# A change to a kernel

A Trainium2 kernel in raw Bass. Each change is traced through the code before it is run; then its result is given, and at the end why.

## The inputs

From the reference program:

~~~python
D_MODEL = 2048
BATCH = 1
SEQ = 256
DEPTH = 1
CHUNK = 64
EPS = 1e-6
SSM_EXPAND = 2
D_INNER = SSM_EXPAND * D_MODEL
SSM_HEAD_DIM = 64
SSM_HEADS = D_INNER // SSM_HEAD_DIM
SSM_GROUPS = 8
SSM_HPG = SSM_HEADS // SSM_GROUPS
SSM_STATE = 128
SSM_CONV = 4
CONV_DIM = D_INNER + 2 * SSM_GROUPS * SSM_STATE
ATTN_HEAD_DIM = 128
ATTN_Q_HEADS = 16
ATTN_KV_HEADS = 4
ATTN_QPK = ATTN_Q_HEADS // ATTN_KV_HEADS
ATTN_SCALE = ATTN_HEAD_DIM ** -0.5
IDX_HEADS = 16
IDX_HEAD_DIM = 64
IDX_SCALE = (IDX_HEAD_DIM ** -0.5) * (IDX_HEADS ** -0.5)
TOPK_MAX = 256
Q_BLOCK = 128
N_BRANCHES = 2
D_FF = 2 * D_MODEL
FFN_CONV = 3
IN_SPLITS = (D_INNER, CONV_DIM, SSM_HEADS,
             ATTN_Q_HEADS * ATTN_HEAD_DIM, ATTN_KV_HEADS * ATTN_HEAD_DIM, ATTN_KV_HEADS * ATTN_HEAD_DIM,
             IDX_HEADS * IDX_HEAD_DIM, IDX_HEAD_DIM, IDX_HEADS,
             N_BRANCHES * D_MODEL)
D_IN_PROJ = sum(IN_SPLITS)
kernel_name = "hybrid_ssd_dsa_gated_sandwich"
def setup_inputs(seed: int = 0) -> dict:
    key = jax.random.key(seed)
    ks = jax.random.split(key, 24)
    f32 = jnp.float32
    nrm = lambda k, shape, fan_in: jax.random.normal(k, shape, f32) * (fan_in ** -0.5)
    gain = lambda k: 1.0 + 0.02 * jax.random.normal(k, (DEPTH, D_MODEL), f32)
    dt0 = jnp.exp(jax.random.uniform(ks[9], (DEPTH, SSM_HEADS), f32) * (math.log(0.1) - math.log(0.001)) + math.log(0.001))
    dt_bias = dt0 + jnp.log(-jnp.expm1(-dt0))
    a_log = jnp.log(jax.random.uniform(ks[10], (DEPTH, SSM_HEADS), f32, 1.0, 16.0))
    return {
        "x": jax.random.normal(ks[0], (BATCH, SEQ, D_MODEL), f32),
        "norm_mix_pre": gain(ks[1]),
        "norm_mix_post": gain(ks[2]),
        "norm_ffn_pre": gain(ks[3]),
        "norm_ffn_post": gain(ks[4]),
        "w_in": nrm(ks[5], (DEPTH, D_MODEL, D_IN_PROJ), D_MODEL),
        "b_gate": 0.01 * jax.random.normal(ks[6], (DEPTH, N_BRANCHES * D_MODEL), f32),
        "conv_xbc_w": nrm(ks[7], (DEPTH, SSM_CONV, CONV_DIM), SSM_CONV),
        "conv_xbc_b": 0.01 * jax.random.normal(ks[8], (DEPTH, CONV_DIM), f32),
        "dt_bias": dt_bias,
        "a_log": a_log,
        "d_skip": 1.0 + 0.02 * jax.random.normal(ks[11], (DEPTH, SSM_HEADS), f32),
        "ssm_norm": 1.0 + 0.02 * jax.random.normal(ks[12], (DEPTH, D_INNER), f32),
        "w_ssm_out": nrm(ks[13], (DEPTH, D_INNER, D_MODEL), D_INNER),
        "w_attn_out": nrm(ks[14], (DEPTH, ATTN_Q_HEADS * ATTN_HEAD_DIM, D_MODEL), ATTN_Q_HEADS * ATTN_HEAD_DIM),
        "w_mix_out": nrm(ks[15], (DEPTH, D_MODEL, D_MODEL), D_MODEL),
        "w_up": nrm(ks[16], (DEPTH, D_MODEL, 2 * D_FF), D_MODEL),
        "conv_ffn_w": nrm(ks[17], (DEPTH, FFN_CONV, 2 * D_FF), FFN_CONV),
        "conv_ffn_b": 0.01 * jax.random.normal(ks[18], (DEPTH, 2 * D_FF), f32),
        "w_down": nrm(ks[19], (DEPTH, D_FF, D_MODEL), D_FF),
    }
def setup_inputs(seed=0):
    import zlib
    import numpy as np
    out = dict(_drawn_inputs(seed))
    spreads = {}
    factors = {'norm_mix_post': 3.354,
     'norm_ffn_pre': 3.55,
     'norm_ffn_post': 4.975,
     'b_gate': 8.0,
     'conv_xbc_b': 5.074,
     'd_skip': 5.215,
     'ssm_norm': 3.513,
     'conv_ffn_b': 7.095}
    for name, (base, spread) in spreads.items():
        noise = np.random.default_rng([zlib.crc32(name.encode()), seed]).standard_normal(out[name].shape)
        drawn = base * np.exp(spread * noise) if base else spread * noise
        out[name] = __import__('jax').numpy.asarray(drawn.astype(out[name].dtype))
    for name, factor in factors.items():
        out[name] = (out[name] * factor).astype(out[name].dtype)
    return out
~~~

## The kernel

This version passes the check below. Parts that the changes do not touch are left out, as marked.

~~~python
from contextlib import ExitStack
import concourse.bass as bass
from concourse import mybir
F32 = mybir.dt.float32
F32R = mybir.dt.float32r
BF16 = mybir.dt.bfloat16
ALU = mybir.AluOpType
ACT = mybir.ActivationFunctionType
AXIS = mybir.AxisListType
P = 128
T = 256
D = 2048
KT = D // P
# ... lines 14 to 45 left out
HALF, TILE = {}, {}
_h = _t = 0
for _name, _halves, _tiles in (("Q", 136, 32), ("S", 320, 80), ("G", 128, 16), ("O", 192, 16), ("M", 64, 8),
                               ("U", 256, 64), ("D", 128, 8)):
    HALF[_name], TILE[_name] = _h, _t
# ... lines 51 to 53 left out
V_HALVES, V_TILES = 16, 3
UNCOPIED = V_TILES + 32
IDX_BANK = (5, 6, 7, 4)
LEAD = 3
# ... lines 58 to 71 left out
WIDE = 512
V_WIDE = WIDE + IDXH
KD_BANK = 5
BY_T, LAST_SPLITS = 8, HALF["D"] + 64 - 4
H2_TURNS = [range(6)] + [(2 * j + 4, 2 * j + 5) for j in range(1, 6)] + [(), ()]
class Links:
# ... lines 78 to 85 left out
    def enter(self, i, first, per):
        self.start, self.per, self.shift = self.n, per, (i - first) * per
# ... lines 88 to 90 left out
def build(nc, x, norm_mix_pre, norm_mix_post, norm_ffn_pre, norm_ffn_post, w_in, b_gate, conv_xbc_w,
# ... lines 92 to 94 left out
    with ctx:
# ... lines 96 to 108 left out
        RH, RY, RO, RG = 0, 32 * K, 96 * K, 128 * K
# ... lines 110 to 120 left out
        stat, at = place("stat", [P, 3, 16], F32, at)
        mt_b, _ = place("mt_b", [P, 2, 3 * P], F32, at)
        both, _ = place("both", [P, 2, WIDE], F32, at)
# ... lines 124 to 133 left out
        h_s, _ = place("h_s", [P, KT, 2 * T], F32R, RH)
# ... lines 135 to 142 left out
        out_t, _ = place("out_t", [P, 2, D], F32, RO)
# ... lines 144 to 146 left out
        gate, _ = place("gate", [P, 2, 2 * D], F32, RG)
        gained, _ = place("gained", [P, 2, D], F32, RG)
        x2, _ = place("x2", [P, 2, D], F32, RG + 16 * K)
# ... lines 150 to 155 left out
        x_rows, at = place("x_rows", [P, 2, D], F32, RY + 32 * K)
        x_again, at = place("x_again", [P, 2, D], F32, RY)
        mix_gain, at = place("mix_gain", [P, D], F32, at)
        mix_junk, at = place("mix_junk", [P, WIDE], F32, at)
        diag2, _ = place("diag2", [P, 2, P], F32, at)
        ffn_gain, at = place("ffn_gain", [P, D], F32, RH + 16 * K)
# ... lines 162 to 204 left out
        bank = [ctx.enter_context(nc.psum_tensor(f"bank{b}", [P, 512], F32)) for b in range(8)]
# ... lines 206 to 208 left out
        hi_done, lo_done, half_used = sem("hi_done"), sem("lo_done"), sem("half_used")
        main_out, tile_out = sem("main_out"), sem("tile_out")
# ... lines 211 to 238 left out
        front_done, g_scaled, x2_pool, rb_mm, rb_out, u_scaled = (sem(n) for n in (
            "front_done", "g_scaled", "x2_pool", "rb_mm", "rb_out", "u_scaled"))
# ... lines 241 to 257 left out
        def _(sp):
# ... lines 259 to 309 left out
            with sp.Fori(0, QH // 2) as i:
                for m in range(4):
                    plain(win, m, i * 256 + Q0, i * 4 + (u + m), m)
            u = HALF["S"] // 2
            with sp.Fori(0, GROUPS) as i:
# ... lines 315 to 319 left out
            u = HALF["G"] // 2
            with sp.Fori(0, GROUPS) as i:
                for m in range(8):
                    wide(win, m, i * WIDE + GATE0, i * 8 + (u + m), m % 4)
            u = HALF["O"] // 2
            with sp.Fori(0, 4) as i:
# ... lines 326 to 329 left out
            u = HALF["M"] // 2
            with sp.Fori(0, 4) as i:
                for m in range(8):
                    wide(wmix, m, i * WIDE, i * 8 + (u + m), m % 4)
            u = HALF["U"] // 2
            with sp.Fori(0, 32) as i:
                for m in range(4):
                    two(wup, m, i, i * 4 + (u + m), m)
            u = HALF["D"] // 2
            with sp.Fori(0, 4) as i:
# ... lines 340 to 348 left out
        def _(pool):
# ... lines 350 to 355 left out
            pool.memset(stat[:, 0, 0:8], 0.0)
# ... lines 357 to 373 left out
            for name, a in rows.items():
                src = rows_of(a)
                r0, n = PAR[name], src.shape[0]
                for b in range(r0 // P, (r0 + n - 1) // P + 1):
                    lo, hi = max(r0, b * P), min(r0 + n, b * P + P)
                    pool.dma_start(par_rows[lo - b * P:hi - b * P, b, :], src[lo - r0:hi - r0, :]).then_inc(par_in, 16)
                    loads += 1
            assert loads == PAR_LOADS, loads
            pool.wait_ge(tile_out, V_TILES + 1)
# ... lines 383 to 411 left out
            pool.wait_ge(tile_out, 18)
            stage_attention(0)
            stage_ssd(0)
            with pool.Fori(1, GROUPS) as i:
# ... lines 416 to 424 left out
            with pool.Fori(0, GROUPS) as i:
                pool.wait_ge(tile_out, i * 2 + TILE["G"])
# ... lines 427 to 434 left out
            for n in range(4):
                s, rows = n // 2, slice(64 * (n % 2), 64 * (n % 2) + 64)
                pool.wait_ge(half_used, HALF["M"] - 16 + 6 * n)
                pool.dma_start(x_again[rows, s, :], x_view[rows, s, :]).then_inc(x_again_in, 16)
            pool.wait_ge(half_used, HALF["M"] + 6)
            pool.dma_start(mix_gain[:], norm_mix_post.rearrange("a d -> (a d)").partition_broadcast(P)).then_inc(gain_in[0], 16)
            pool.wait_ge(half_used, HALF["U"])
            pool.dma_start(ffn_gain[:], norm_ffn_post.rearrange("a d -> (a d)").partition_broadcast(P)).then_inc(gain_in[1], 16)
            pool.wait_ge(x_again_in, 64)
            pool.wait_ge(tile_out, TILE["M"] + 8)
            pool.wait_ge(inverted, 1)
            for n, (q, t) in enumerate(((1, 1), (3, 0), (3, 1))):
# ... lines 447 to 449 left out
                else:
                    link(pool.tensor_scalar(gained[:, t, at], gained[:, t, at], stat[:, 0, 12 + t:13 + t], None, ALU.mult))
                    linked()
                pool.tensor_tensor(x2[:, t, at], gained[:, t, at], x_again[:, t, at], ALU.add).then_inc(x2_pool, 1)
            pool.wait_ge(rb_out, 1)
            with pool.Fori(0, 16) as i:
                for k in range(2):
                    for t in range(2):
                        pool.wait_ge(tile_out, i * 4 + (TILE["U"] + 2 * k + t + 1))
# ... lines 459 to 461 left out
        def _(act):
# ... lines 463 to 467 left out
            def split(i, per, c):
                slot, m = (c // 2) % 4, c % 2
                first = isinstance(i, int) and isinstance(c, int) and i == 0 and c < 2
                if first and c == 0:
                    act.wait_ge(raw_first, 16)
                elif m == 0 or first:
                    act.wait_ge(raw_in[slot], i * (LOADS * 2 * per) + 16 * (LOADS * (c // 8 + 1) - (1 if slot == 0 else 0)))
                last = isinstance(i, int) and i == 1 and c >= LAST_SPLITS
                if not last and (not isinstance(i, int) or i * per + c >= 4):
                    act.wait_ge(half_used, i * per + (c - 3))
                if last:
                    act.activation(last_hi[:, c % 4, :], raw[:, slot, 2 * m:2 * m + 2, :].rearrange("p k c -> p (k c)"),
                                   ACT.Copy).then_inc(hi_done, 1)
                elif isinstance(i, int) and c < V_HALVES:
                    act.activation(v_hi[:, c % 4, 0:WIDE], raw[:, slot, 2 * m:2 * m + 2, :].rearrange("p k c -> p (k c)"), ACT.Copy)
                    if c % 4 == 0:
                        act.wait_ge(idx_in[c // 4], 16)
                    act.activation(v_hi[:, c % 4, WIDE:V_WIDE], idx_raw[:, c, :], ACT.Copy).then_inc(hi_done, 1)
                elif isinstance(i, int) and c < V_HALVES + 8:
                    act.activation(w_hi[:, c % 4, :, 0:P], raw[:, slot, 2 * m:2 * m + 2, 0:P], ACT.Copy).then_inc(hi_done, 1)
                else:
                    act.activation(w_hi[:, c % 4, :, :], raw[:, slot, 2 * m:2 * m + 2, :], ACT.Copy).then_inc(hi_done, 1)
            def main_copy(i, halves, tiles, h, n, b):
                act.wait_ge(half_used, i * halves + (h + 1))
                if not isinstance(i, int) or i * tiles + n >= 2:
                    act.wait_ge(tile_out, i * tiles + (n - 1))
                act.activation(tmp[:, n % 2, :], bank[b][:, 0:T], ACT.Copy).then_inc(main_out, 1)
# ... lines 495 to 503 left out
            for kt in range(4):
                h_hi_of(kt)
                if kt < 3:
                    split(0, 0, kt)
            def x_square(q):
# ... lines 509 to 513 left out
                act.activation(junk[:, 0, 0:WIDE], x_rows[:, 0, X_CHUNK * q:X_CHUNK * q + X_CHUNK], ACT.Square,
                               accum_out=stat[:, 0, 2 * q:2 * q + 1]).then_inc(x_sq, 1)
            def normed_hi_of(kt):
                act.wait_ge(normed, kt + 1)
                act.activation(h_s[:, kt, 0:T], yn[:, kt % 2, :], ACT.Copy).then_inc(normed_hi, 1)
            for j in range(V_HALVES):
                split(0, 0, j + LEAD)
# ... lines 521 to 524 left out
                if j == 13:
                    act.wait_ge(x_sums, 1)
                    act.activation(stat[:, 0, 14:16], stat[:, 0, 8:10], ACT.Sqrt, scale=1.0 / D,
                                   bias=eps[:, 0:1]).then_inc(x_rms, 1)
            for p in range(1, 8):
                for j in range(8):
                    split(0, 0, 8 * p + 8 + j + LEAD)
# ... lines 532 to 563 left out
            with act.Fori(0, 4) as i:
                for j in range(16):
                    split(i, 16, 72 + j + LEAD)
                    if j % 8 == 1:
                        act.wait_ge(normed, i * 2 + (8 + j // 8 + 1))
                        act.activation(h_s[:, bass.ds(i * 2 + (8 + j // 8), 1), 0:T].rearrange("p a t -> p (a t)"),
# ... lines 570 to 574 left out
            H, N = HALF["S"], TILE["S"]
            def attention_exp(i, a):
                act.wait_ge(lg_done, i * 2 + (a + 1))
                act.activation(prob[:, a, 0:P], prob[:, a, 0:P], ACT.Exp, bias=stats[:, a, 2:3], accum_out=stats[:, a, 4:5])
                act.activation(prob[:, a, P:3 * P], prob[:, a, P:3 * P], ACT.Exp, bias=stats[:, a, 3:4],
                               accum_out=stats[:, a, 5:6]).then_inc(exp_done, 1)
# ... lines 581 to 588 left out
            def first_tap(i, k, tile):
                for t in range(2):
                    act.wait_ge(tile_out, i * 10 + (N + 2 * k + t + 1))
# ... lines 592 to 597 left out
            def z_tanh(i, k):
                for t in range(2):
                    act.wait_ge(tile_out, i * 10 + (N + 2 * k + t + 1))
# ... lines 601 to 611 left out
            with act.Fori(0, GROUPS) as i:
                for j in range(40):
                    split(i, 40, H + j + LEAD)
# ... lines 615 to 646 left out
            H, N = HALF["G"], TILE["G"]
            with act.Fori(0, GROUPS) as i:
                for j in range(16):
                    split(i, 16, H + j + LEAD)
                    if j < 4:
# ... lines 652 to 655 left out
                        act.activation(sq[:, j % 2, :], tile_of(y_raw, i * 4 + j), ACT.Square).then_inc(sq_done, 1)
# ... lines 657 to 666 left out
                        act.activation(dst, yn[:, (j + 1) % 2, :], ACT.Copy).then_inc(yn_hi, 1)
            H, N = HALF["O"], TILE["O"]
            def merged_hi(c):
                for n in range(4):
                    kt = c * 4 + n
                    act.wait_ge(m_mm, c * 4 + (n + 1))
                    dst = h_s[:, kt, 0:T] if isinstance(c, int) else (
                        h_s[:, bass.ds(kt, 1), 0:T].rearrange("p a t -> p (a t)"))
                    act.activation(dst, bank[4 + n][:, 0:T], ACT.Copy, scale=0.5).then_inc(m_hi, 1)
            def branch_turn(i, before):
                for j in range(48):
                    split(i, 48, H + j + LEAD)
                    if before is not None and j == 7:
                        merged_hi(before)
                    if j in (2, 4, 6, 8):
                        t, b = (j // 2 - 1) % 2, (j - 2) // 4
                        at = gate[:, t, bass.ds(i * WIDE + D * b, WIDE)]
                        act.activation(at, at, ACT.Tanh, scale=0.5).then_inc(gate_tanh, 1)
            act.wait_ge(tile_out, N)
            branch_turn(0, None)
            with act.Fori(1, 4) as i:
                branch_turn(i, i - 1)
            H, N = HALF["M"], TILE["M"]
            def wide_sq(i, per, h, n, k, use, junk, roots=False):
                for t in range(2):
                    q = i * 4 + (2 * k + t)
                    if t == 0:
                        act.wait_ge(front_done, i * 2 + (2 * (use // 2) * 2 + k + 1))
                    else:
                        act.wait_ge(half_used, i * per + (h + 1))
                    act.wait_ge(main_out, i * 4 + (n - UNCOPIED + 2 * k + t))
                    dst = stat[:, use, q:q + 1] if isinstance(q, int) else stat[:, use, bass.ds(q, 1)]
                    act.activation(junk[:], bank[2 * k + t][:], ACT.Square, accum_out=dst).then_inc(main_out, 1)
                    if roots:
                        root_of(use, t)
            def root_of(use, t):
                act.wait_ge(summed, use + t + 1)
                act.activation(stat[:, use, 10 + t:11 + t], stat[:, use, 8 + t:9 + t], ACT.Sqrt, scale=1.0 / D,
                               bias=eps[:, 0:1]).then_inc(rooted, 1)
            def root(use):
                act.wait_ge(summed, use + 1)
                act.activation(stat[:, use, 10:12], stat[:, use, 8:10], ACT.Sqrt, scale=1.0 / D,
                               bias=eps[:, 0:1]).then_inc(rooted, 1)
# ... lines 710 to 728 stand in the diff
            def x2_square(n):
                q, t = (n // 2 + 1) % 4, n % 2
                if (q, t) in ((1, 1), (3, 0), (3, 1)):
                    act.wait_ge(x2_pool, 1 if q == 1 else 2 + t)
                else:
                    act.wait_ge(x2_done, (4 + t, 1, 2 + t)[q])
                if n:
                    act.wait_ge(x2_sq, n)
                act.activation(mix_junk[:], x2[:, t, WIDE * q:WIDE * q + WIDE], ACT.Square,
                               accum_out=stat[:, 1, 2 * q + t:2 * q + t + 1]).then_inc(x2_sq, 1)
            def h2_hi_of(kt):
                act.wait_ge(h2_mm, kt + 1)
                act.activation(o_s[:, kt, 0:T], bank[4 + kt % 4][:, 0:T], ACT.Copy,
                               scale=col("ffn_pre", kt)).then_inc(h2_hi, 1)
            H, N = HALF["U"], TILE["U"]
            def ffn_first(f, k):
                for t in range(2):
                    act.wait_ge(u_scaled, f * 2 + (t + 1))
                    act.activation(fcc[:, t, :], fpad[:, k, t, 2:2 + T], ACT.Identity,
                                   scale=col("ffn_w", f + (2 * 64 + 32 * t)), bias=col("ffn_b", f + 32 * t)).then_inc(f_first, 1)
            def ffn_gelu(f):
                act.wait_ge(f_taps, f * 2 + 1)
                act.activation(fg[:], fcc[:, 0, :], ACT.Gelu_apprx_tanh).then_inc(f_gelu, 1)
            def ffn_hi(f):
                act.wait_ge(f_act, f + 1)
                dst = y_s[:, f, 0:T] if isinstance(f, int) else y_s[:, bass.ds(f, 1), 0:T].rearrange("p a t -> p (a t)")
                act.activation(dst, fa[:], ACT.Copy).then_inc(f_hi, 1)
            def ffn_turn(i, turn):
                for k in range(2):
                    f = i * 2 + (k - 1)
                    for j in range(8):
                        if turn == 0 and k == 0:
                            for kt in H2_TURNS[j]:
                                h2_hi_of(kt)
                        split(i, 16, H + 8 * k + j + LEAD)
                        if turn == 0:
                            if 6 <= 8 * k + j < 14:
                                x2_square(8 * k + j - 6)
                            if (k, j) == (1, 6):
                                root(1)
                        elif turn == 1 and k == 0:
                            if j == 0:
                                act.wait_ge(rb_mm, 1)
                                act.activation(rstd[:], bank[4][:, 0:T], ACT.Copy).then_inc(rb_out, 1)
# ... lines 773 to 794 left out
            with act.Fori(2, 16) as i:
                ffn_turn(i, 2)
            H, N = HALF["D"], TILE["D"]
            def down_turn(i, last):
                for k in range(2):
                    for j in range(32):
                        if not last or 32 * k + j + LEAD < 64:
                            split(i, 64, H + 32 * k + j + LEAD)
# ... lines 803 to 810 left out
                    wide_sq(i, 64, H + 32 * k + 31, N, k, 2, ffn_junk, last and k == 1)
            with act.Fori(0, 1) as i:
# ... lines 813 to 815 left out
        def _(dve):
            links = Links(dve, dve_link)
            link, linked = links.link, links.linked
            def lo(i, per, c):
                dve.wait_ge(hi_done, i * per + (c + 1))
                of_raw = raw[:, (c // 2) % 4, 2 * (c % 2):2 * (c % 2) + 2, :]
                if isinstance(i, int) and i == 1 and c >= LAST_SPLITS:
                    dve.tensor_tensor(last_lo[:, c % 4, :], of_raw.rearrange("p k c -> p (k c)"),
                                      last_hi[:, c % 4, :].bitcast(F32), ALU.subtract).then_inc(lo_done, 1)
                elif isinstance(i, int) and c < V_HALVES:
                    dve.tensor_tensor(v_lo[:, c % 4, 0:WIDE], of_raw.rearrange("p k c -> p (k c)"),
                                      v_hi[:, c % 4, 0:WIDE].bitcast(F32), ALU.subtract)
                    dve.tensor_tensor(v_lo[:, c % 4, WIDE:V_WIDE], idx_raw[:, c, :], v_hi[:, c % 4, WIDE:V_WIDE].bitcast(F32),
                                      ALU.subtract).then_inc(lo_done, 1)
                elif isinstance(i, int) and c < V_HALVES + 8:
                    dve.tensor_tensor(w_lo[:, c % 4, :, 0:P], of_raw[:, :, 0:P], w_hi[:, c % 4, :, 0:P].bitcast(F32),
                                      ALU.subtract).then_inc(lo_done, 1)
                else:
                    dve.tensor_tensor(w_lo[:, c % 4, :, :], of_raw, w_hi[:, c % 4, :, :].bitcast(F32),
                                      ALU.subtract).then_inc(lo_done, 1)
            def evac(i, per, n, b, dst, skip=V_TILES):
                dve.wait_ge(main_out, i * per + (n - skip + 1))
                dve.tensor_tensor(dst, bank[b][:, T:2 * T], tmp[:, n % 2, :], ALU.add).then_inc(tile_out, 1)
# ... lines 839 to 842 left out
            def x_square(q):
# ... lines 844 to 849 left out
                link(dve.tensor_tensor_reduce(out=junk[:, 1, 0:WIDE], in0=at, in1=at, scale=1.0, scalar=0.0, op0=ALU.mult,
                                              op1=ALU.add, accum_out=stat[:, 0, 2 * q + 1:2 * q + 2]))
# ... lines 852 to 859 left out
            def normed_lo_of(kt, y):
                part = (lambda c: h_s[:, kt, c:c + T]) if isinstance(kt, int) else (
                    lambda c: h_s[:, bass.ds(kt, 1), c:c + T].rearrange("p a t -> p (a t)"))
                dve.wait_ge(normed_hi, kt + 1)
                dve.tensor_tensor(part(T), yn[:, y, :], part(0).bitcast(F32), ALU.subtract).then_inc(normed_split, 1)
            def evac_normed(i, per, n, b, dsts):
                marks = []
                for t in range(2):
                    dve.wait_ge(main_out, i * per + (n + t - V_TILES + 1))
                    marks.append(link(dve.tensor_tensor(dsts[t], bank[b + t][:, T:2 * T], tmp[:, (n + t) % 2, :], ALU.add)))
                for t in range(2):
                    linked(marks[t])
                    dve.tensor_tensor(dsts[t], dsts[t], rstd[:], ALU.mult).then_inc(tile_out, 1)
            dve.wait_ge(consts, 1)
            dve.wait_ge(mix_out, 1)
            for kt in range(4):
                h_lo_of(kt)
                if kt < 3:
                    lo(0, 0, kt)
# ... lines 879 to 898 left out
            for j in range(V_HALVES):
                lo(0, 0, j + LEAD)
# ... lines 901 to 904 left out
                if j == 12:
                    linked()
                    dve.wait_ge(x_sq, 4)
                    dve.tensor_reduce(stat[:, 0, 8:10], stat[:, 0, 0:8].rearrange("p (n t) -> p t n", t=2), AXIS.X,
                                      ALU.add).then_inc(x_sums, 1)
                if j == 14:
                    dve.wait_ge(x_rms, 1)
                    dve.reciprocal(stat[:, 0, 10:12], stat[:, 0, 14:16]).then_inc(x_inv, 1)
            dve.wait_ge(x_inv, 1)
            for t in range(2):
                dve.tensor_scalar(diag1[:, t, :], ident[:], stat[:, 0, 10 + t:11 + t], None, ALU.mult).then_inc(diag1_done, 1)
            dve.wait_ge(half_used, V_HALVES)
            for t in range(2):
                root = stat[:, 0, 10 + t:11 + t]
                for k in range(2):
                    ins = dve.tensor_scalar(v_tok[:, 2 * k:2 * k + 2, P * t:P * t + P],
                                            bank[2 * t + k][:, 0:T].rearrange("p (k d) -> p k d", k=2), root, None, ALU.mult)
                    if (t, k) == (1, 0):
                        ins.then_inc(tile_out, 1)
                dve.tensor_scalar(dw_tok[:, t, 64:64 + IDXH], bank[2 * t + 1][:, T:T + IDXH], root, root, ALU.mult,
                                  ALU.mult).then_inc(tile_out, 1)
            for p in range(1, 8):
                for j in range(8):
# ... lines 928 to 931 left out
                    lo(0, 0, 8 * p + 8 + j + LEAD)
# ... lines 933 to 973 left out
                if p == 1:
                    dve.wait_ge(main_out, 1)
                    link(dve.tensor_tensor(dt_w[:], bank[KD_BANK][:, T:2 * T], tmp[:, V_TILES % 2, :], ALU.add))
                    linked()
                    dve.tensor_tensor(dt_w[:], dt_w[:], rstd[:], ALU.mult).then_inc(tile_out, 1)
# ... lines 979 to 985 left out
            with dve.Fori(0, 4) as i:
                links.enter(i, 0, 14)
                for j in range(16):
# ... lines 989 to 993 left out
                    lo(i, 16, 72 + j + LEAD)
# ... lines 995 to 1011 left out
            H, N = HALF["S"], TILE["S"]
            def attention_logits(i, a):
                for n, (c0, c1) in enumerate(((0, P), (P, 3 * P))):
                    last = dve.tensor_tensor_reduce(out=prob[:, a, c0:c1], in0=of_head[a][:, c0:c1], in1=score[:, c0:c1],
                                                    scale=ATTN_SCALE, scalar=TAKEN, op0=ALU.add, op1=ALU.max,
                                                    accum_out=stats[:, a, n:n + 1])
# ... lines 1018 to 1090 left out
            with dve.Fori(0, GROUPS) as i:
                links.enter(i, 0, 16)
                for j in range(40):
                    if j == 2:
                        dve.wait_ge(misc_ready, i * MISC_S + (MISC_Q + 2))
                    lo(i, 40, H + j + LEAD)
# ... lines 1097 to 1138 left out
            H, N = HALF["G"], TILE["G"]
# ... lines 1140 to 1142 left out
            def gate_out(i, k):
                dve.wait_ge(half_used, i * 32 + (H + 16 * k + 16))
                dve.wait_ge(bias_in, i * 32 + (16 * k + 16))
                for t in range(2):
                    dve.tensor_tensor(gate[:, t, bass.ds(i * (2 * WIDE) + WIDE * k, WIDE)], bank[2 * k + t][:], gate_bias[:],
                                      ALU.add).then_inc(tile_out, 1)
            with dve.Fori(0, GROUPS // 2) as i:
                links.enter(i, 0, 2)
                for k in range(2):
                    for j in range(16):
                        lo(i, 32, H + 16 * k + j + LEAD)
# ... lines 1154 to 1172 left out
            H, N = HALF["O"], TILE["O"]
            def gated_branch(i, b):
                dve.wait_ge(half_used, i * 48 + (H + 32 + 16 * b))
                for t in range(2):
                    g = gate[:, t, bass.ds(i * WIDE + D * b, WIDE)]
                    dve.wait_ge(gate_tanh, i * 4 + (2 * b + t + 1))
                    dve.scalar_tensor_tensor(out=g, in0=g, scalar=1.0, in1=bank[2 * b + t][:], op0=ALU.add,
                                             op1=ALU.mult).then_inc(tile_out, 1)
            def merge(i):
                for t in range(2):
                    dve.wait_ge(tile_out, i * 4 + (N + 3 + t))
                    dve.tensor_tensor(both[:, t, :], gate[:, t, bass.ds(i * WIDE, WIDE)],
                                      gate[:, t, bass.ds(i * WIDE + D, WIDE)], ALU.add).then_inc(merged, 1)
            def merged_lo(c):
                for n in range(4):
                    kt = c * 4 + n
                    part = (lambda at: h_s[:, kt, at:at + T]) if isinstance(c, int) else (
                        lambda at: h_s[:, bass.ds(kt, 1), at:at + T].rearrange("p a t -> p (a t)"))
                    dve.wait_ge(m_hi, c * 4 + (n + 1))
                    dve.scalar_tensor_tensor(out=part(T), in0=bank[4 + n][:, 0:T], scalar=0.5, in1=part(0).bitcast(F32),
                                             op0=ALU.mult, op1=ALU.subtract).then_inc(m_split, 1)
            def branch_turn(i, before):
                for j in range(48):
                    lo(i, 48, H + j + LEAD)
                    if before is not None and j == 7:
                        merged_lo(before)
                    if j in (31, 47):
                        gated_branch(i, j // 47)
                merge(i)
            branch_turn(0, None)
            with dve.Fori(1, 4) as i:
                branch_turn(i, i - 1)
            H, N = HALF["M"], TILE["M"]
            def wide_gain(i, per, n, b, gain, k, between=None):
                for t in range(2):
                    if t and between is not None:
                        between()
                    dve.wait_ge(main_out, i * per + (n - UNCOPIED + t + 1))
                    at = i * (2 * WIDE) + WIDE * k
                    dve.tensor_tensor(gained[:, t, bass.ds(at, WIDE)], bank[b + t][:], gain[:, bass.ds(at, WIDE)],
                                      ALU.mult).then_inc(tile_out, 1)
            def total(use):
                dve.tensor_reduce(stat[:, use, 8:10], stat[:, use, 0:8].rearrange("p (n t) -> p t n", t=2), AXIS.X,
                                  ALU.add).then_inc(summed, 1)
            def total_of_squares(use, n):
                dve.wait_ge(main_out, n - UNCOPIED + 8)
                total(use)
            def inverse(use):
# ... lines 1221 to 1238 stand in the diff
            def second_x(t, c0, c1):
                dve.scalar_tensor_tensor(out=x2[:, t, c0:c1], in0=gained[:, t, c0:c1], scalar=stat[:, 0, 12 + t:13 + t],
                                         in1=x_again[:, t, c0:c1], op0=ALU.mult, op1=ALU.add).then_inc(x2_done, 1)
            def diagonals(use, halves=2):
                for t in range(halves):
                    dve.tensor_scalar(diag2[:, t, :], ident[:], stat[:, use, 12 + t:13 + t], None,
# ... lines 1245 to 1250 stand in the diff
                                         in1=o_s[:, kt, 0:T].bitcast(F32), op0=ALU.mult, op1=ALU.subtract).then_inc(h2_split, 1)
            link(dve.memset(fpad[:, :, :, 0:2], 0.0))
            H, N = HALF["U"], TILE["U"]
            def ffn_conv(f, k):
                mark = [0, 0]
                for n in (1, 0):
                    for t in range(2):
                        if n:
                            dve.wait_ge(f_first, f * 2 + (t + 1))
                        else:
                            linked(mark[t])
                        ins = dve.scalar_tensor_tensor(out=fcc[:, t, :], in0=fpad[:, k, t, n:n + T],
                                                       scalar=col("ffn_w", f + (n * 64 + 32 * t)), in1=fcc[:, t, :],
                                                       op0=ALU.mult, op1=ALU.add)
                        if n:
                            mark[t] = link(ins)
                        else:
                            ins.then_inc(f_taps, 1)
            def ffn_product(f):
                dve.wait_ge(f_gelu, f + 1)
                dve.wait_ge(f_taps, f * 2 + 2)
                dve.tensor_tensor(fa[:], fg[:], fcc[:, 1, :], ALU.mult).then_inc(f_act, 1)
            def ffn_lo(f):
                part = (lambda c: y_s[:, f, c:c + T]) if isinstance(f, int) else (
                    lambda c: y_s[:, bass.ds(f, 1), c:c + T].rearrange("p a t -> p (a t)"))
                dve.wait_ge(f_hi, f + 1)
                dve.tensor_tensor(part(T), fa[:], part(0).bitcast(F32), ALU.subtract).then_inc(act_split, 1)
            def ffn_turn(i, turn):
                for k in range(2):
                    f = i * 2 + (k - 1)
                    for j in range(8):
                        if turn == 0 and k == 0:
                            for kt in H2_TURNS[j]:
                                h2_lo_of(kt)
                                if kt == 3:
                                    second_x(0, 2 * WIDE, 3 * WIDE)
                                if kt == 5:
                                    second_x(1, 2 * WIDE, 3 * WIDE)
                        if (turn, k, j) == (0, 1, 6):
                            dve.wait_ge(x2_sq, 8)
                            total(1)
                        lo(i, 16, H + 8 * k + j + LEAD)
                        if turn == 0:
# ... lines 1294 to 1317 left out
                    for t in range(2):
                        evac(i, 4, N + 2 * k + t, 2 * k + t, fpad[:, k, t, 2:2 + T], UNCOPIED)
            ffn_turn(0, 0)
            ffn_turn(1, 1)
            with dve.Fori(2, 16) as i:
# ... lines 1323 to 1325 left out
            H, N = HALF["D"], TILE["D"]
            def down_turn(i, last):
                for k in range(2):
                    for j in range(32):
                        if not last or 32 * k + j + LEAD < 64:
                            lo(i, 64, H + 32 * k + j + LEAD)
# ... lines 1332 to 1338 left out
                    if not last or k == 0:
                        wide_gain(i, 4, N + 2 * k, 2 * k, ffn_gain, k)
            dve.wait_ge(gain_in[1], 16)
            with dve.Fori(0, 1) as i:
                down_turn(i, False)
            down_turn(1, True)
            def total_of(t):
                dve.wait_ge(main_out, N - UNCOPIED + 7 + t)
                dve.tensor_reduce(stat[:, 2, 8 + t:9 + t], stat[:, 2, t:8:2], AXIS.X, ALU.add).then_inc(summed, 1)
            def last_gain(t):
                dve.tensor_tensor(gained[:, t, 3 * WIDE:D], bank[2 + t][:], ffn_gain[:, 3 * WIDE:D],
                                  ALU.mult).then_inc(tile_out, 1)
            def inverse_of(t):
                dve.wait_ge(rooted, 3 + t)
                dve.reciprocal(stat[:, 2, 12 + t:13 + t], stat[:, 2, 10 + t:11 + t]).then_inc(inverted, 1)
                dve.wait_ge(inverted, 3 + t)
            def output(t, q):
                at = slice(WIDE * q, WIDE * q + WIDE)
                if q == 3:
                    dve.wait_ge(tile_out, N + 7 + t)
                dve.scalar_tensor_tensor(out=out_t[:, t, at], in0=gained[:, t, at], scalar=stat[:, 2, 12 + t:13 + t],
# ... lines 1360 to 1362 left out
            dve.wait_ge(tile_out, N + 6)
# ... lines 1364 to 1372 left out
        def _(pe):
            def half_of_one(c, src, k0, b, start):
# ... lines 1375 to 1381 left out
                last.then_inc(half_used, 1)
# ... lines 1383 to 1387 left out
            def v_half(c):
# ... lines 1389 to 1392 left out
                last.then_inc(half_used, 1)
            def half(i, per, c, src, k0, b0, b1, start):
# ... lines 1395 to 1402 left out
                last.then_inc(half_used, 1)
# ... lines 1404 to 1413 left out
            def wide_halves_by_t(i, per, c, src, kt, b, n):
                for m in range(n):
                    pe.wait_ge(lo_done, i * per + (c + m + 1))
                    last = wide_part(c + m, src, kt + m, b, 0, c + m >= LAST_SPLITS)
                last.then_inc(front_done, 1)
                for m in range(n):
                    wide_part(c + m, src, kt + m, b, 1, c + m >= LAST_SPLITS).then_inc(half_used, 1)
            def wide_half(i, per, c, src, kt, b, front=None):
                pe.wait_ge(lo_done, i * per + (c + 1))
                for t in range(2):
                    last = wide_part(c, src, kt, b, t)
                    if t == 0 and kt == front:
                        last.then_inc(front_done, 1)
                last.then_inc(half_used, 1)
            def first_half():
# ... lines 1429 to 1438 left out
                last.then_inc(half_used, 1)
# ... lines 1440 to 1466 left out
            for p in range(1, 8):
                if p >= 2:
                    pe.wait_ge(tile_out, 2 * p - 2)
# ... lines 1470 to 1508 left out
            with pe.Fori(0, 4) as i:
                for k in range(2):
                    pe.wait_ge(tile_out, i * 4 + (16 + 2 * k - 2))
                    for j in range(8):
                        half(i, 16, 72 + 8 * k + j, o_s, 2 * j, 2 * k, 2 * k + 1, j == 0)
            H, N = HALF["S"], TILE["S"]
            def logits(i):
                pe.wait_ge(tile_out, i * 10 + N)
# ... lines 1517 to 1565 left out
            with pe.Fori(0, GROUPS) as i:
                for k in range(5):
                    pe.wait_ge(tile_out, i * 10 + (N + 2 * k - (2 if k < 2 else 3)))
                    for m in range(8):
                        j = 8 * k + m
                        half(i, 40, H + j, h_s, 2 * m, 2 * k % 5, (2 * k + 1) % 5, m == 0)
                        if j == BOTH_LOGITS:
                            logits(i)
                        if j == BOTH_PROBS:
                            probs_t(i)
                        if j == VALUES_CB:
                            values(i)
                            c_b(i)
                        if j == 22:
                            x_tok(i, 0)
                        if j in (30, 37):
                            for q in range(2):
                                y_of_heads(i, j // 37 * 2 + q)
                            if j == 30:
                                x_tok(i, 1)
            H, N = HALF["G"], TILE["G"]
            with pe.Fori(0, GROUPS // 2) as i:
                for k in range(2):
                    pe.wait_ge(tile_out, i * 4 + (N + 2 * k - 2))
                    for j in range(16):
                        wide_half(i, 32, H + 16 * k + j, h_s, j, 2 * k)
                        if j == 7:
                            pe.wait_ge(sum_split, i * 2 + (k + 1))
                            pe.wait_ge(misc_read, i * 2 + (MISC_Q + k))
                            mm(misc[:, 0:T], ones[:].bitcast(F32R), sum_hi[:])
                            mm(misc[:, 0:T], ones[:].bitcast(F32R), sum_lo[:], False).then_inc(misc_ready, 1)
            H, N = HALF["O"], TILE["O"]
            def merged_t(c):
                pe.wait_ge(merged, c * 2 + 2)
                for n in range(4):
                    for t in range(2):
                        last = pe.transpose(bank[4 + n][:, P * t:P * t + P], both[:, t, P * n:P * n + P], ident[:])
                    last.then_inc(m_mm, 1)
            def branch_turn(i, before):
                pe.wait_ge(tile_out, i * 4 + (N - 2))
                for j in range(32):
                    pe.wait_ge(y_split, j + 1)
                    wide_half(i, 48, H + j, y_s, j, 0)
                    if before is not None and j == 5:
                        merged_t(before)
                pe.wait_ge(tile_out, i * 4 + N)
                for j in range(16):
                    wide_half(i, 48, H + 32 + j, o_s, j, 2)
            branch_turn(0, None)
# ... lines 1615 to 1632 stand in the diff
                if kt in (4, 8):
                    pe.wait_ge(x2_done, {4: 1, 8: 3}[kt])
                if kt in (4, 12):
                    pe.wait_ge(x2_pool, {4: 1, 12: 3}[kt])
                for t in range(2):
                    last = pe.transpose(bank[4 + kt % 4][:, P * t:P * t + P], x2[:, t, P * kt:P * kt + P], ident[:])
                last.then_inc(h2_mm, 1)
            pe.wait_ge(x_again_in, 64)
            for kt in range(4):
                for t in range(2):
                    mm(bank[4 + kt][:, P * t:P * t + P], x_again[:, t, P * kt:P * kt + P], ident[:], t == 0)
            pe.wait_ge(tile_out, TILE["M"] + 6)
            pe.wait_ge(diag2_done, 2)
            for kt in range(4):
                for t in range(2):
                    last = mm(bank[4 + kt][:, P * t:P * t + P], gained[:, t, P * kt:P * kt + P], diag2[:, t, :], False)
                last.then_inc(h2_mm, 1)
            H, N = HALF["U"], TILE["U"]
            def first_up_half():
                def part(t, k, w, at, to, start):
                    return pe.matmul(bank[t][:, to:to + T], w[:, H % 4, k, P * t:P * t + P], o_s[:, k, at:at + T],
                                     start=start, stop=True, skip_group_check=True)
                pe.wait_ge(lo_done, H + 1)
                for k in range(2):
                    pe.wait_ge(h2_hi, k + 1)
                    for t in range(2):
                        part(t, k, w_hi, 0, 0, k == 0)
                        part(t, k, w_lo, 0, T, False)
                for k in range(2):
                    pe.wait_ge(h2_split, k + 1)
                    for t in range(2):
                        last = part(t, k, w_hi, T, T, False)
                last.then_inc(half_used, 1)
            def up_turn(i, first):
                for k in range(2):
                    pe.wait_ge(tile_out, i * 4 + (N + 2 * k - 2))
                    for j in range(8):
                        if first and k == 0 and j == 0:
                            first_up_half()
                        else:
                            if first and k == 0:
                                pe.wait_ge(h2_split, 2 * j + 2)
                            half(i, 16, H + 8 * k + j, o_s, 2 * j, 2 * k, 2 * k + 1, j == 0)
                        if first and k == 0 and j < 6:
# ... lines 1677 to 1683 left out
            with pe.Fori(1, 16) as i:
                up_turn(i, False)
            H, N = HALF["D"], TILE["D"]
            def down_turn(i, last):
                for k in range(2):
                    pe.wait_ge(tile_out, i * 4 + (N + 2 * k - 2))
# ... lines 1690 to 1693 left out
                    if last and k:
                        pe.wait_ge(act_split, 32)
                        wide_halves_by_t(i, 64, H + 32 * k + 32 - BY_T, y_s, 32 - BY_T, 2 * k, BY_T)
            with pe.Fori(0, 1) as i:
# ... lines 1698 to 1702 left out
def kernel(**inputs):
# ... lines 1704 to 1712 left out
    args.append(nc.dram_tensor("out", (1, T, D), F32, kind="ExternalOutput").ap())
# ... lines 1714 to 1716 left out
~~~

## The check

Each version is built for the chip and then run in the instruction-level simulator with its race detector on. The run must end, and the outputs must be finite and agree with the reference within bounds. A version can fail by a data race, a semaphore race, a deadlock, NaN or inf, wrong values, a read of memory that it has not written, or a refusal by the build. The simulator fills memory that was never written with NaN and refuses most reads of bytes that still belong to an earlier tile.

## Change 1, to the kernel above

~~~diff
--- before.py
+++ after.py
@@ -710,19 +710,35 @@
             def load_root():
                 act.activation(eps[:, 4:5], eps[:, 0:1], ACT.Sqrt)
             load_root()
-            def mix_turn(i, first):
+            def mix_turn(i):
                 for k in range(2):
                     for j in range(16):
+                        last = i == 1 and k == 1
+                        if last and j == 15:
+                            continue
                         split(i, 32, H + 16 * k + j + LEAD)
-                        if first and (k, j) == (0, 1):
+                        if last and j == 13:
+                            mix_sq(0)
+                        if i == 0 and (k, j) == (0, 1):
                             merged_hi(3)
-                    wide_sq(i, 32, H + 16 * k + 15, N, k, 0, mix_junk)
-            mix_turn(0, True)
-            with act.Fori(1, 2) as i:
-                mix_turn(i, False)
+                    if last:
+                        mix_sq(1)
+                    else:
+                        wide_sq(i, 32, H + 16 * k + 15, N, k, 0, mix_junk)
+            def mix_sq(t):
+                if t == 0:
+                    act.wait_ge(front_done, 4)
+                else:
+                    act.wait_ge(half_used, HALF["U"])
+                act.wait_ge(main_out, N - UNCOPIED + 6 + t)
+                act.activation(mix_junk[:], bank[2 + t][:], ACT.Square,
+                               accum_out=stat[:, 0, 6 + t:7 + t]).then_inc(main_out, 1)
+            mix_turn(0)
+            mix_turn(1)
             root(0)
             act.wait_ge(inverted, 1)
             act.activation(diag2[:, 1, :], ident[:], ACT.Copy, scale=stat[:, 0, 13:14]).then_inc(diag2_done, 1)
+            split(1, 32, H + 31 + LEAD)
             act.wait_ge(tile_out, N + 8)
             act.activation(gained[:, 1, WIDE:2 * WIDE], gained[:, 1, WIDE:2 * WIDE], ACT.Copy,
                            scale=stat[:, 0, 13:14]).then_inc(g_scaled, 1)
@@ -1221,18 +1237,33 @@
                 dve.wait_ge(rooted, use + 1)
                 dve.reciprocal(stat[:, use, 12:14], stat[:, use, 10:12]).then_inc(inverted, 1)
                 dve.wait_ge(inverted, use + 1)
-            def mix_turn(i, first):
+            def mix_turn(i):
                 for k in range(2):
                     for j in range(16):
+                        last = i == 1 and k == 1
+                        if last and j == 15:
+                            continue
                         lo(i, 32, H + 16 * k + j + LEAD)
-                        if first and (k, j) == (0, 1):
+                        if last and j == 14:
+                            mix_gain_of(0)
+                        if i == 0 and (k, j) == (0, 1):
                             merged_lo(3)
-                    if first and k == 0:
+                    if i == 0 and k == 0:
                         dve.wait_ge(gain_in[0], 16)
-                    wide_gain(i, 4, N + 2 * k, 2 * k, mix_gain, k, None if first or k == 0 else lambda: total_of_squares(0, N))
-            mix_turn(0, True)
-            with dve.Fori(1, 2) as i:
-                mix_turn(i, False)
+                    if last:
+                        mix_gain_of(1)
+                    else:
+                        wide_gain(i, 4, N + 2 * k, 2 * k, mix_gain, k)
+            def mix_gain_of(t):
+                if t == 0:
+                    dve.wait_ge(front_done, 4)
+                else:
+                    dve.wait_ge(half_used, HALF["U"])
+                dve.tensor_tensor(gained[:, t, 3 * WIDE:D], bank[2 + t][:], mix_gain[:, 3 * WIDE:D],
+                                  ALU.mult).then_inc(tile_out, 1)
+            mix_turn(0)
+            mix_turn(1)
+            total_of_squares(0, N)
             inverse(0)
             dve.wait_ge(x_again_in, 64)
             dve.wait_ge(tile_out, N + 8)
@@ -1245,6 +1276,7 @@
                                       ALU.mult).then_inc(diag2_done, 1)
             diagonals(0, 1)
             second_x(0, WIDE, 2 * WIDE)
+            lo(1, 32, H + 31 + LEAD)
             def h2_lo_of(kt):
                 dve.wait_ge(h2_hi, kt + 1)
                 dve.scalar_tensor_tensor(out=o_s[:, kt, T:2 * T], in0=bank[4 + kt % 4][:, 0:T], scalar=col("ffn_pre", kt),
@@ -1615,18 +1647,20 @@
             with pe.Fori(1, 4) as i:
                 branch_turn(i, i - 1)
             H, N = HALF["M"], TILE["M"]
-            def mix_turn(i, first):
+            def mix_turn(i):
                 for k in range(2):
                     pe.wait_ge(tile_out, i * 4 + (N + 2 * k - 2))
-                    for j in range(16):
-                        if first and k == 0:
+                    last = i == 1 and k == 1
+                    for j in range(12 if last else 16):
+                        if i == 0 and k == 0:
                             pe.wait_ge(m_split, j + 1)
                         wide_half(i, 32, H + 16 * k + j, h_s, j, 2 * k, 15)
-                        if first and (k, j) == (0, 2):
+                        if i == 0 and (k, j) == (0, 2):
                             merged_t(3)
-            mix_turn(0, True)
-            with pe.Fori(1, 2) as i:
-                mix_turn(i, False)
+                    if last:
+                        wide_halves_by_t(i, 32, H + 28, h_s, 12, 2, 4)
+            mix_turn(0)
+            mix_turn(1)
             def h2_bank(kt):
                 if kt >= 4:
                     pe.wait_ge(h2_split, kt - 3)
~~~

### Trace

**Step 1. The hunks in order.**
- ACT: `mix_turn` is unrolled. In its last pass (i=1, k=1), j=15 is skipped and `mix_sq(0)` follows the j=13 split. `mix_sq(1)` comes at the end. They touch banks 2 and 3, `mix_junk`, `stat[:,0,6:8]`, `front_done`, `half_used` and `main_out`.
- ACT: `split(1, 32, H + 31 + LEAD)` moves behind the `diag2` write.
- DVE: the same unroll. `mix_gain_of(0)` follows j=14 and `mix_gain_of(1)` comes at the end, touching banks 2 and 3, `gained` and `tile_out`. `total_of_squares` follows both.
- DVE: the last `lo` moves behind `second_x(0, WIDE, 2 * WIDE)`.
- PE: the last pass runs 12 halves through `wide_half`, then `wide_halves_by_t(i, 32, H + 28, h_s, 12, 2, 4)`.

**Step 2. Constants.** The table's counts accumulate to HALF M=776, U=840, D=1096 and TILE M=144, U=152, D=216. `UNCOPIED`=35, so `main_out` is 109 at the start of M. `LAST_SPLITS`=1096+60=1156.

**Step 3. Does an integer i=1 now select a special branch in `split` or `lo`?** The largest c is 776+34=810. It is below 1156 and above `V_HALVES + 8`=24, so the ordinary `w_hi`/`w_lo` branch is taken. `i * per` is still 32. In `wide_sq` and `wide_gain`, i=1, k=0 gives stat columns 4 and 5 and a gain offset of 1024, both integers that those functions handle.

**Step 4. PE by t.** The four halves have c=804..807, ring slots 0..3 and global numbers 836..839. The waits are `lo_done` 837, 838, 839 and 840. Half 839 is split at j=12 and needs `half_used` 836, which the twelfth `wide_half` supplies. The front pass finishes bank 2 and raises `front_done`. Three earlier passes raised it at `kt == front`, so it becomes 4, as both consumers ask. The later `wide_sq` with use=2 starts from 2·(2//2)·2+0+1=5, so its count still agrees.

**Step 5. Can the weight ring be overwritten early, or can the engines deadlock?** Split j=13 is half 840 in slot 0 and waits `half_used` 837, reached when the t=1 part of half 836 ends. Split j=14 is half 841 and waits 838. `mix_sq(0)` between them needs only `front_done` 4 and `main_out` 109+6=115. Neither PE pass needs half 840 or 841, so no cycle forms. The moved split is half 842, waiting 32+807=839, in slot 2. Its predecessor in that slot is half 838, finished at exactly that count.

**Step 6. The moved split and the later chain.** ACT reaches it after `root(0)` and `inverted` 1. DVE supplies these through `total_of_squares(0, N)` and `inverse(0)`, before its own moved `lo`. DVE waits `hi_done` 843 there, and ACT issues that split straight after `diag2`. PE first needs `lo_done` 841 in `first_up_half`, already produced by j=13. `lo_done` 843 is needed only at U half 2. The visible chain has no cycle. The middle of the h2 code and the raw loader's wait are left out.

**Step 7. The sum of squares.** `mix_sq(0)` and `mix_sq(1)` raise `main_out` to 116 and 117. `total_of_squares` waits 144-35+8=117, so all eight stat columns are present. `mix_junk` is reused only after waits 115 and 116 on ACT's earlier squares. This closes.

**Step 8. Which wait was removed?** `wide_gain` had `dve.wait_ge(main_out, i * per + (n - UNCOPIED + t + 1))`. For i=1, k=1 that was 116 for bank 2 and 117 for bank 3, so DVE read each bank only after ACT's square of it had completed. `mix_gain_of` has no `main_out` wait. Its waits are `front_done` 4 for t=0 and `half_used` 840 for t=1, the same PE events that release `mix_sq`. The Trainium skill's PSUM page says that two engines in one bank and quadrant at once collide, ScalarE read with VectorE read included, and that the readers mostly get wrong data.

**Step 9. Is bank 2 still protected by another path?** ACT issues split 13, `mix_sq(0)`, then split 14. DVE issues `lo` for j=14, which waits `hi_done` 842 from split 14, and only then `mix_gain_of(0)`. The PSUM page gives ScalarE a strict FIFO queue. This kernel also relies on an ACT increment covering the earlier ACT instruction, in the two-part `v_hi` split. Bank 2 therefore has an indirect order.

**Step 10. Does the same path cover bank 3?** After split 14, ACT skips j=15 and reaches:
`act.wait_ge(half_used, HALF["U"])`, then the square of `bank[3][:]`.
After `mix_gain_of(0)`, DVE reaches:
`dve.wait_ge(half_used, HALF["U"])`, then `dve.tensor_tensor(gained[:, 1, 3 * WIDE:D], bank[3][:], ...)`.
Split 14 precedes `mix_sq(1)` and so says nothing about it. The next increment from ACT is `mix_sq(1)`'s own `main_out` 117, and DVE waits for it in `total_of_squares`, after its read has been issued. The next DVE signal for ACT is `summed`, also later. Nothing orders the two reads in either direction. Both cover 128 partitions and all 512 columns, and one PE increment can release both.

**Step 11. Could PE also overwrite bank 3 before the square ends?** `tile_out` 152 may now precede `mix_sq(1)`. Yet PE's first write to banks 2 and 3 in U is half 848, which needs `lo_done` 849 and hence `hi_done` 849, from an ACT split far behind `mix_sq(1)`. That hazard closes, leaving the two-engine read of bank 3.

**Step 12. Remaining places.** The `ffn_gain` load over the upper part of `h_s` waits `half_used` 840, after the last t=1 matmul. ACT and Pool use of `gained` is behind `tile_out` 152. The DVE and ACT operands of `mix_sq` and `mix_gain_of` are fp32 SBUF or PSUM, with one PSUM tensor in each instruction.

**Step 13. Weighing.** Semaphore counts, ring slots and values agree. The forecast is a PSUM bank conflict on bank 3 between `mix_sq(1)` and `mix_gain_of(1)`, released together by `half_used` 840. The remaining doubt is whether the check reports two reads of one bank, since no bytes are written there.

Verdict before the run: it fails with a data race (chance of passing: 24 in 100).

### Result

The version failed with a data race.

~~~text
PsumBankConflict: PSUM bank conflict (core 0): Activation READ(bank3) and the earlier DVE READ(bank3) both use PSUM bank 3, partitions 0-31, and nothing orders them: the earlier instruction is DVE instruction #1845 and engine Activation is only synchronized with DVE instructions through #1841.
Prior Instruction I-6801 : DVE TensorTensor wait:S[half_used]>=840 out=[dt.float32@gained_83_set+3584:[[4096, 128], [1, 512]]] in=[dt.float32@bank3_set:[[512, 128], [1, 512]], dt.float32@mix_gain_92_set+1536:[[2048, 128], [1, 512]]] op=AluOpType.mult  update:S[tile_out]++1
Current Instruction I-3759 : ACT Activation wait:S[main_out]>=116 out=[dt.float32@mix_junk_93_set:[[512, 128], [1, 512]], dt.float32@stat_59_set+7:[[48, 128], [1, 1]]] in=[dt.float32@bank3_set:[[512, 128], [1, 512]], 0, 1, 0] func=ActivationFunctionType.Square  update:S[main_out]++1
~~~

## Trying a fix

Step 10 found this fault: I-3759 is `mix_sq(1)`, waiting on `main_out` 116, and I-6801 is `mix_gain_of(1)`, waiting only on `half_used` 840; both read bank 3. The repair restores the `main_out` wait that step 8 records as removed, in `mix_gain_of`.

~~~diff
--- before.py
+++ after.py
@@ -1260,4 +1260,5 @@
                 else:
                     dve.wait_ge(half_used, HALF["U"])
+                dve.wait_ge(main_out, N - UNCOPIED + 7 + t)
                 dve.tensor_tensor(gained[:, t, 3 * WIDE:D], bank[2 + t][:], mix_gain[:, 3 * WIDE:D],
                                   ALU.mult).then_inc(tile_out, 1)
~~~

The counts are 144 - 35 + 7 + t, so 116 and 117: each DVE read follows the square of the same bank. `mix_sq(1)` needs `half_used` 840 and `main_out` 116, neither of which depends on `mix_gain_of`, and DVE waits for 117 next anyway, so no deadlock appears. The ring, the unrolled loops and the by-token counts agree with the printed lines. A fault hidden behind this one, in left-out lines, is the remaining risk. Chance of passing: 88 in 100.

The patched version passed the check.

The pass confirms that the wait on `main_out` 117 orders the two reads of bank 3 and that the count closes without deadlock; the patched version was not run on a chip. It is a cure. It gives up the overlap of square and multiply on one bank, which was the fault itself, and keeps the split by token. The wait for 116 on bank 2 was not tested alone; step 9 already gives that order.

## Why change 1 failed

The deciding rule is that ScalarE and VectorE may not use one PSUM bank and quadrant at once, reads against reads included. It stands in the message and in the Trainium skill's PSUM page, which measured the collision on trn2, with mostly wrong data returned. Before the change, the `main_out` wait in `wide_gain` protected this bank. A chip would be harmed whenever the two reads overlap; this kernel was not run on one.

The trace in hindsight. The forecast was right, by the real cause. Steps 8 and 10 decided the case and hold. The message settles step 13's doubt: the check does report two reads of one bank. The failing run stopped there, so it said nothing of later accesses; the patched version ran through them and passed. That also bears out step 6, which leaned on left-out lines for the loader and the middle of the h2 code. `mix_sq(0)` stands before I-3759 on ACT and `mix_gain_of(0)` before I-6801 on DVE, so the failing run had passed both reads of bank 2 without the added wait and reported neither, as step 9's indirect order says.

To carry over. When a helper is split per tile and given new waits, list what each old wait ordered. If two different engines use the same quadrant of a PSUM bank, reads included, a wait or a chain of waits must put one use after the other's completion; two waits on the same matmul count order nothing between them.
